# A change to a kernel

A Trainium2 kernel in Tile. Each change is traced through the code before it is run; then its result is given, and at the end why.

## The inputs

From the reference program:

~~~python
D_MODEL = 1024
BATCH = 1
SEQ = 512
DEPTH = 2
GRID_W = 64
CTX_LEN = 256
N_MIXERS = 4
HEAD_DIM = 64
ATTN_SCALE = HEAD_DIM ** -0.5
ROPE_THETA = 10000.0
NORM_EPS = 1e-6
Q_BLOCK = 128
N_MOD = 6
DA_HEADS = D_MODEL // (2 * HEAD_DIM)
NA_HEADS = D_MODEL // HEAD_DIM
NA_ROWS_MAX = 8
NA_COLS = 16
LRU_WIDTH = D_MODEL
LRU_BLOCK = 256
LRU_BLOCKS = LRU_WIDTH // LRU_BLOCK
LRU_CONV = 4
LRU_C = 8.0
GQA_Q_HEADS = D_MODEL // HEAD_DIM
GQA_KV_HEADS = GQA_Q_HEADS // 4
D_FF = 4 * D_MODEL
N_MIXERS_2 = 2
N_ATT_LAYERS = (DEPTH + 1) // 2
N_SSM_LAYERS = DEPTH // 2
ATT_HEADS = 16
ATT_KV_HEADS = 4
ATT_GROUP = ATT_HEADS // ATT_KV_HEADS
ATT_DIM = ATT_HEADS * HEAD_DIM
ATT_IN_DIM = ATT_DIM + 2 * ATT_KV_HEADS * HEAD_DIM
WINDOW = 128
BLOCK = 128
SPAN = BLOCK + 2 * WINDOW
ROPE_BASE = 10000.0
ROPE_AXIS_DIM = HEAD_DIM // 2
SSM_D_INNER = 2 * D_MODEL
SSM_HEAD_DIM = 64
SSM_HEADS = SSM_D_INNER // SSM_HEAD_DIM
SSM_GROUPS = 4
SSM_GROUP_HEADS = SSM_HEADS // SSM_GROUPS
def setup_inputs(seed=0):
    out = dict(first_inputs(seed))
    for name, value in second_inputs(seed + 1).items():
        if name != "x":
            out[name + "_2"] = value
    return out
def setup_inputs(seed=0):
    import zlib
    import numpy as np
    out = dict(_drawn_inputs(seed))
    spreads = {}
    factors = {'norm1_g': 8.0,
     'norm2_g': 4.361,
     'a_q_norm_g': 8.0,
     'a_k_norm_g': 8.0,
     'a_lambda_q1': 8.0,
     'a_lambda_k1': 8.0,
     'a_lambda_q2': 8.0,
     'a_lambda_k2': 8.0,
     'a_subln_g': 8.0,
     'b_q_norm_g': 8.0,
     'b_k_norm_g': 8.0,
     'b_rpb': 54.398,
     'ctx_2': 6.304,
     'c_ctx_2': 3.811,
     'b_mod_2': 3.087,
     'att_sink_2': 8.0,
     'ssm_conv_b_2': 8.0,
     'ssm_d_2': 8.0,
     'ssm_norm_g_2': 33.51}
    for name, (base, spread) in spreads.items():
        noise = np.random.default_rng([zlib.crc32(name.encode()), seed]).standard_normal(out[name].shape)
        drawn = base * np.exp(spread * noise) if base else spread * noise
        out[name] = jnp.asarray(drawn.astype(out[name].dtype))
    for name, factor in factors.items():
        out[name] = (out[name] * factor).astype(out[name].dtype)
    return out
~~~

## The kernel

This version passes the check below. Parts that the changes do not touch are left out, as marked.

~~~python
import math
from contextlib import ExitStack
import numpy as np
import concourse.bass as bass
from concourse import mybir
from concourse.masks import make_identity
F32 = mybir.dt.float32
F32R = mybir.dt.float32r
AF = mybir.ActivationFunctionType
ALU = mybir.AluOpType
AX = mybir.AxisListType
PSUM = bass.MemoryType.PSUM
D = 1024
KC = 8
TL = 512
TC = 256
NEG = -1.0e30
LAT = (0, 0, TL)
LA = (0, 0, 256)
LB = (0, 256, 256)
CTX = (1, 0, TC)
# ... lines 22 to 33 left out
def _w2(w):
    k = w.shape[0] // 512
    return np.ascontiguousarray(w.reshape(k, 4, 128, 2, 2, 256).transpose(0, 3, 2, 4, 1, 5))
def _wmod(w):
    return np.ascontiguousarray(w.reshape(KC, 128, 24, 256).transpose(2, 1, 0, 3))
def _rope_da():
    t = np.arange(TL)
    row, col = (t % 8).astype(np.float32), (t // 8).astype(np.float32)
# ... lines 42 to 49 left out
def _rope_gqa():
    t = np.arange(TL)
    row, col = (t // 64).astype(np.float32), (t % 64).astype(np.float32)
# ... lines 53 to 61 left out
NA_LO = (0, 0, 1, 2)
NA_HI = (2, 3, 4, 4)
NA_W = tuple(128 * (b - a) for a, b in zip(NA_LO, NA_HI))
def _na_bias(rpb):
# ... lines 66 to 68 left out
    cs = np.clip(c - 8, 0, 48)
# ... lines 70 to 85 left out
def _tri():
    i = np.arange(128)
    f = (i[:, None] <= i[None, :]).astype(np.float32)
    return np.ascontiguousarray(np.stack([f, f.T], 1))
def _rep(v):
    v = np.asarray(v).reshape(1, -1)
    return np.ascontiguousarray(np.repeat(v, 128, axis=0))
def pack(i):
    i = {k: _np(v) for k, v in i.items()}
    o = {}
    x = i["x"][0].reshape(8, 64, D).transpose(1, 0, 2).reshape(TL, D)
# ... lines 97 to 99 left out
    o["cv"] = np.ascontiguousarray(np.stack(
# ... lines 101 to 106 left out
    o["w2"] = np.stack([_w2(w) for w in (*i["w_mlp2"], *i["ff_w2_2"])])
    u = []
    for w in (i["a_w_qkv"][0], i["b_w_qkv"][0]):
        w = w.reshape(D, 3, 8, 128)
        u += [_wB(w[:, :, h].reshape(D, 384)) for h in range(8)]
# ... lines 112 to 118 left out
    o["subg"] = np.ascontiguousarray(i["a_subln_g"][0].reshape(128, 1))
    c, s = _rope_da()
    c2, s2 = _rope_gqa()
    o["rope"] = np.ascontiguousarray(np.stack([c, s, c2, s2], 1))
    o["nab"] = _na_bias(i["b_rpb"][0])
    o["gmask"] = _gqa_mask()
    o["sink"] = _rep(i["att_sink_2"][0])
    w = i["ssm_w_in_2"][0]
    z, xs, b, c = w[:, :2048], w[:, 2048:4096], w[:, 4096:4608], w[:, 4608:5120]
    cols = []
    for g in range(4):
        cols += [xs[:, 512 * g:512 * g + 512], b[:, 128 * g:128 * g + 128], c[:, 128 * g:128 * g + 128],
                 z[:, 512 * g:512 * g + 512]]
    o["ws"] = _wA(np.concatenate(cols, 1))
    o["wdt"] = np.ascontiguousarray(w[:, 5120:].reshape(KC, 128, 64).transpose(1, 0, 2))
    cw = np.concatenate([i["ssm_conv_w_2"][0], i["ssm_conv_b_2"]], 0)
    cw = _vec(cw, 24)
    order = [j for g in range(4) for j in (4 * g, 4 * g + 1, 4 * g + 2, 4 * g + 3, 16 + g, 20 + g)]
    o["conv"] = np.ascontiguousarray(cw[:, :, order].transpose(0, 2, 1))
    o["dtb"] = np.ascontiguousarray(i["ssm_dt_bias_2"][0].reshape(64, 1))
# ... lines 139 to 145 stand in the diff
    def __init__(self, tc, I, out, es):
        self.tc, self.nc, self.I, self.out = tc, tc.nc, I, out
        self.es = es
        pool = lambda name, bufs, **k: es.enter_context(tc.tile_pool(name=name, bufs=bufs, **k))
        self.cp = pool("const", 1)
        self.wp = pool("w", 1)
        self.xp = pool("x", KC)
        self.ap = pool("a", 2 * KC)
        self.np_ = pool("n", 1)
        self.sm = pool("small", 6)
        self.mm = pool("mm", 2, space=PSUM)
        self.tp = pool("tp", 2, space=PSUM)
        self.dram = pool("dram", 1, space=bass.MemoryType.DRAM)
        self.k = 0
        self.modT = {}
        self.modq = []
        self.turn = 0
    def nm(self, s="t"):
        self.k += 1
        return f"{s}{self.k}"
    def scope(self, name, bufs, **k):
        return self.tc.tile_pool(name=name, bufs=bufs, reuse_waits="tile", **k)
    def load(self, pool, key, shape=None, ap=None, eng=None):
        src = self.I[key] if ap is None else ap
        shape = list(src.shape) if shape is None else shape
        t = pool.tile(shape, F32, name=self.nm(key), tag=self.nm(key))
        (eng or self.nc.scalar).dma_start(t, src)
        return t
    def small(self, n=1, tag="sm"):
        return self.sm.tile([128, n], F32, name=self.nm("sm"), tag=f"{tag}{n}")
    def consts(self):
# ... lines 177 to 179 left out
        self.ident = cp.tile([128, 128], F32, name="ident")
        make_identity(nc, self.ident)
        self.ones = cp.tile([128, 128], F32, name="ones")
        nc.gpsimd.memset(self.ones, 1.0 / 1024.0)
        self.eps6 = cp.tile([128, 1], F32, name="eps6")
        nc.gpsimd.memset(self.eps6, 1e-6)
        self.eps5 = cp.tile([128, 1], F32, name="eps5")
        nc.gpsimd.memset(self.eps5, 1e-5)
        self.cv = self.load(cp, "cv")
        self.bmod = self.load(cp, "bmod")
        self.ng = self.load(cp, "ng")
        self.lng = self.load(cp, "lng")
# ... lines 192 to 196 left out
    def sigmoid(self, out, x, tmp):
        nc = self.nc
        nc.gpsimd.tensor_scalar(tmp, x, -80.0, None, op0=ALU.max)
        nc.scalar.activation(tmp, tmp, AF.Exp, scale=-1.0)
        nc.scalar.activation(tmp, tmp, AF.Ln, bias=1.0)
        nc.scalar.activation(out, tmp, AF.Exp, scale=-1.0)
    def mod_start(self, l):
        self.modT[l] = self.cp.tile([128, 48, 2], F32, name=f"modT{l}")
    def mod_piece(self, l, c):
        nc = self.nc
        with self.tc.high_priority():
            raw = self.wp.tile([128, KC, 256], F32, name=self.nm("wmod"), tag="wr", bufs=2)
# ... lines 209 to 215 left out
            row = self.np_.tile([128, 256], F32, name=self.nm("mrow"), tag="mrow", bufs=1)
            nc.scalar.copy(row, ps)
            pt = self.tp.tile([128, 256], F32, name=self.nm("mpt"), tag="tp")
# ... lines 219 to 229 left out
    def wload(self, src):
        nc = self.nc
        _, two, a, b = src.shape
        raw = self.wp.tile([128, two, a, b], F32, name=self.nm("wr"), tag="wr", bufs=2)
        nc.sync.dma_start(raw, src)
        r = []
        for s in range(two):
            hi = self.wp.tile([128, a, b], F32R, name=self.nm("wh"), tag="wh", bufs=4)
            lo = self.wp.tile([128, a, b], F32R, name=self.nm("wl"), tag="wl", bufs=4)
            nc.scalar.copy(hi, raw[:, s])
            nc.vector.tensor_sub(lo, raw[:, s], hi)
            r.append((hi, lo))
        self.pump()
        return r
    def mm3(self, ps, lh, ll, rh, rl, first, last):
        mm = self.nc.tensor.matmul
        mm(ps, lh, rh, start=first, stop=False)
        mm(ps, lh, rl, start=False, stop=False)
        mm(ps, ll, rh, start=False, stop=last)
# ... lines 249 to 251 left out
    def xtile(self, s):
        pool, n = (self.xp, TL) if s == 0 else (self.cxp, TC)
        return pool.tile([128, n], F32, name=self.nm("x"), tag=f"x{s}", bufs=KC)
# ... lines 255 to 266 left out
    def ntile(self, n):
        return self.np_.tile([128, n], F32, name=self.nm("n"), tag="n", bufs=4)
    def bcast(self, ap, n, last):
        return ap.unsqueeze(2).to_broadcast([128, n, last])
    def colsum(self, x, r, square):
        nc = self.nc
        _, o, n = r
        c = slice(o, o + n)
        acc = self.np_.tile([128, n], F32, name=self.nm("acc"), tag="acc", bufs=2)
# ... lines 276 to 287 left out
        ps = self.tp.tile([128, 512], F32, name=self.nm("nps"), tag="tp")
# ... lines 289 to 292 left out
        rs = self.np_.tile([128, n], F32, name=self.nm("rs"), tag="rs", bufs=2)
        nc.scalar.activation(rs, ps, AF.Ln, bias=eps)
        nc.scalar.activation(rs, rs, AF.Exp, scale=-0.5)
# ... lines 296 to 300 left out
        A = self.sm.tile([128, KC], F32, name=self.nm("A"), tag="A", bufs=6)
        nc.vector.scalar_tensor_tensor(A, self.mod(l, 3 * which + 1, s), 1.0, self.ng[:, l, which], op0=ALU.add, op1=ALU.mult)
        sh = self.mod(l, 3 * which, s)
        rs = self.rstd(self.colsum(x, r, True), n, self.eps6)
# ... lines 305 to 309 left out
    def gemm(self, pool, piece, a, r, nk, sub, cols):
        _, o, n = r
        t = slice(o, o + n)
        ps = pool.tile([128, 512], F32, name=self.nm("ps"), tag="mm")
        hi, lo = piece[sub]
        for k in range(nk):
            self.mm3(ps[:, :n], hi[:, k, cols], lo[:, k, cols], a[k][0][:, t], a[k][1][:, t], k == 0, k == nk - 1)
        return ps[:, :n]
    def add_gated(self, x, m, r, ps, g):
        c = slice(r[1], r[1] + r[2])
        self.nc.vector.scalar_tensor_tensor(x[r[0]][m][:, c], ps, g[:, m:m + 1], x[r[0]][m][:, c], op0=ALU.mult, op1=ALU.add)
    def mlp(self, l, x, a, head, tail, done=None):
# ... lines 322 to 324 left out
        H = slice(0, 128)
# ... lines 326 to 339 left out
                            h[s][k] = (hp.tile([128, w], F32R, name=self.nm("hh"), tag=f"hh{s}", bufs=8),
                                       hp.tile([128, w], F32R, name=self.nm("hl"), tag=f"hl{s}", bufs=8))
# ... lines 342 to 370 left out
        H = slice(0, 128)
# ... lines 372 to 391 left out
        nc.scalar.activation(y, y, AF.Exp, scale=-0.5)
# ... lines 393 to 397 left out
    def qkv_tile(self, pieces, a, i, c0=0):
        s, tok = (0, slice(i * 128, i * 128 + 128)) if i < 4 else (1, slice((i - 4) * 128, (i - 4) * 128 + 128))
        ps = self.mm.tile([128, 384], F32, name=self.nm("qkv"), tag="mm")
# ... lines 401 to 408 left out
        nb = len(pairs)
        for b0 in range(0, nb, 2):
            bs = range(b0, min(b0 + 2, nb))
            pt = self.tp.tile([128, len(bs), 2, 128], F32, name=self.nm("pt"), tag="tp")
# ... lines 413 to 421 left out
        mm = self.nc.tensor.matmul
        mm(out, q[0][rows, qc], k[0][rows, kc], start=True, stop=False)
        mm(out, q[0][rows, qc], k[1][rows, kc], start=False, stop=False)
        mm(out, q[1][rows, qc], k[0][rows, kc], start=False, stop=True)
# ... lines 426 to 455 left out
                    raw = p.tile([128, 2, 4, 64], F32, name=self.nm("raw"), tag="raw", bufs=2)
                    xc = p.tile([128, 2, 4, 64], F32, name=self.nm("xc"), tag="xc", bufs=2)
# ... lines 458 to 489 left out
                            S = sp.tile([128, 1024], F32, name=self.nm("S"), tag="s")
# ... lines 491 to 505 left out
                            pt = self.tp.tile([128, per, 128], F32, name=self.nm("pt"), tag="tp")
# ... lines 507 to 520 left out
                    pt = self.tp.tile([128, ng * 128], F32, name=self.nm("pt"), tag="tp")
# ... lines 522 to 529 left out
        nt = nk // 128
        S = S[:, 512 - w:768]
# ... lines 532 to 541 left out
        nc.scalar.activation(e, e if w else S, AF.Exp, bias=mx, accum_out=sums[:, 0:1])
# ... lines 543 to 550 left out
            pt = self.tp.tile([128, t1 - t0, 128], F32, name=self.nm("pt"), tag="tp")
# ... lines 552 to 557 left out
    def neighbourhood(self, a, o):
        nc, tc = self.nc, self.tc
        with self.scope("na", 1) as p, self.scope("nas", 2, space=PSUM) as sp:
# ... lines 561 to 568 left out
            for u in range(8):
# ... lines 570 to 575 left out
                    raw = p.tile([128, 2, nh, 64], F32, name=self.nm("raw"), tag="raw", bufs=2)
                    xc = p.tile([128, 2, nh, 64], F32, name=self.nm("xc"), tag="xc", bufs=2)
# ... lines 578 to 593 left out
                for qt in range(4):
# ... lines 595 to 599 left out
                    for m in range(2):
                        rows = slice(64 * m, 64 * m + 64)
                        S = sp.tile([128, 1024], F32, name=self.nm("S"), tag="s")
# ... lines 603 to 608 left out
    def gqa(self, a, o):
        nc, tc = self.nc, self.tc
        with self.scope("ga", 1) as p, self.scope("gas", 2, space=PSUM) as sp:
# ... lines 612 to 615 left out
            for g in range(4):
                pieces = [self.wload(self.I["wqkv"][16 + g, kh]) for kh in range(2)]
                V = p.tile([128, 6, 64], F32, name=self.nm("V"), tag="V", bufs=2)
                R = [[p.tile([128, 512], F32R, name=self.nm("R"), tag="r", bufs=5) for _ in range(2)] for _ in range(2)]
                A = [[p.tile([128, 768], F32R, name=self.nm("A"), tag="t", bufs=4) for _ in range(2)] for _ in range(2)]
                K = [p.tile([128, 768], F32R, name=self.nm("K"), tag="k", bufs=3) for _ in range(2)]
                for i0 in (0, 2, 4):
                    raw = p.tile([128, 2, 6, 64], F32, name=self.nm("raw"), tag="raw", bufs=2)
# ... lines 624 to 630 left out
                    if i0 < 4:
                        xc = p.tile([128, 2, 6, 64], F32, name=self.nm("xc"), tag="xc", bufs=1)
# ... lines 633 to 648 left out
                for qt in range(6):
                    q = slice(128 * qt, 128 * qt + 128)
                    lo, hi = (max(qt - 1, 0), min(qt + 2, 4)) if qt < 4 else (0, 0)
                    w = 128 * (hi - lo)
                    for pr in range(2):
                        pv = self.tp.tile([128, 128], F32, name=self.nm("pv"), tag="tp")
                        for hh in range(2):
                            rows = slice(64 * hh, 64 * hh + 64)
                            S = sp.tile([128, 1024], F32, name=self.nm("S"), tag="s")
# ... lines 658 to 660 left out
                            vs = [V[:, j] for j in [*range(lo, hi), 4, 5]]
                            h = 4 * g + 2 * pr + hh
                            self.soft_pv(p, S, w, self.gmask(mask, qt, w), sink[:, h:h + 1], vs, pv, hh)
                        s, c = (0, q) if qt < 4 else (1, slice(128 * (qt - 4), 128 * (qt - 4) + 128))
                        nc.scalar.copy(ots[s][pr][:, c], pv)
# ... lines 666 to 670 left out
    def layer_norm(self, x, r, l, which, a=None, ml=None, part=None, scale=None):
        nc = self.nc
        s, o, n = r
        c = slice(o, o + n)
        g, b = self.lng[:, l, 2 * which], self.lng[:, l, 2 * which + 1]
        col = lambda t, k: t[:, k:k + 1]
        if a is not None:
            Ag, Bs = (self.sm.tile([128, KC], F32, name=self.nm("A"), tag="A", bufs=6) for _ in range(2))
            sc, sh = self.mod(ml, part + 1, s), self.mod(ml, part, s)
            nc.vector.scalar_tensor_tensor(Ag, sc, 1.0, g, op0=ALU.add, op1=ALU.mult)
            nc.vector.scalar_tensor_tensor(Bs, sc, 1.0, b, op0=ALU.add, op1=ALU.mult)
            nc.vector.tensor_add(Bs, Bs, sh)
        if scale is not None:
            g2, b2 = (self.sm.tile([128, KC], F32, name=self.nm("A"), tag="A", bufs=6) for _ in range(2))
            nc.vector.tensor_scalar(g2, g, scale, None, op0=ALU.mult)
            nc.vector.tensor_scalar(b2, b, scale, None, op0=ALU.mult)
# ... lines 687 to 690 left out
        rs = self.rstd(self.colsum(x, r, True), n, self.eps5)
        for kc in range(KC):
            xk = x[kc][:, c]
            nc.vector.tensor_mul(xk, xk, rs)
            if a is not None:
                t = self.ntile(n)
                nc.scalar.activation(t, xk, AF.Identity, scale=col(Ag, kc), bias=col(Bs, kc))
                self.split(t, a[kc][0][:, c], a[kc][1][:, c])
        for kc in range(KC):
            xk = x[kc][:, c]
            (nc.vector if a is None else nc.gpsimd).tensor_scalar(xk, xk, col(g, kc), col(b, kc), op0=ALU.mult, op1=ALU.add)
    def mod2(self, x, a, r, l, part):
        nc = self.nc
        s, o, n = r
        c = slice(o, o + n)
        A = self.sm.tile([128, KC], F32, name=self.nm("A"), tag="A", bufs=6)
        nc.vector.tensor_scalar(A, self.mod(l, part + 1, s), 1.0, None, op0=ALU.add)
        sh = self.mod(l, part, s)
        for kc in range(KC):
# ... lines 710 to 784 stand in the diff
        w = self.conv[:, ci]
        nc.vector.tensor_scalar(out, raw[:, 0:n], w[:, 0:1], w[:, 5:6], op0=ALU.mult, op1=ALU.add)
        for j in range(1, 5):
            nc.vector.scalar_tensor_tensor(out, raw[:, j:j + n], w[:, j:j + 1], out, op0=ALU.mult, op1=ALU.add)
        t = self.ntile(n)
        self.sigmoid(t, out, t)
        nc.gpsimd.tensor_mul(out, out, t)
# ... lines 792 to 798 stand in the diff
        v = lambda t: t.rearrange("p (h d) -> p h d", h=8)
        self.S0 = self.dram.tile([4, 128, 2, 512], F32, name="S0")
        with self.scope("sc", 1) as p, self.scope("scp", 4, space=PSUM) as yp:
            for g in range(4):
                f = []
                for k in range(3):
# ... lines 805 to 812 stand in the diff
                Bt = p.tile([128, 2, 128], F32, name=self.nm("Bt"), tag="Bt", bufs=2)
                for i in range(2):
                    nc.tensor.transpose(pb[:, i], f[4][:, 128 * i:128 * i + 128], self.ident)
                nc.scalar.copy(Bt, pb)
                st = {}
                for i in range(2):
                    pt = self.tp.tile([128, 512], F32, name=self.nm("pt"), tag="tp")
                    for j in range(4):
                        nc.tensor.transpose(pt[:, 128 * j:128 * j + 128], f[j][:, 128 * i:128 * i + 128], self.ident)
                    for d in range(2):
                        xd = p.tile([128, 512], F32, name=self.nm("xd"), tag="xd", bufs=3)
                        nc.vector.tensor_mul(v(xd), v(pt), self.bcast(self.dtd[:, 4 + i, 32 * d + 8 * g:32 * d + 8 * g + 8], 8, 64))
                        ps = yp.tile([128, 512], F32, name=self.nm("st"), tag="y")
                        nc.tensor.matmul(ps, Bt[:, i], xd, start=True, stop=True)
                        st[i, d] = ps
                S = p.tile([128, 2, 512], F32, name=self.nm("S"), tag="S", bufs=2)
                for d, (i0, i1) in enumerate(((0, 1), (1, 0))):
                    t = p.tile([128, 512], F32, name=self.nm("s0"), tag="s0", bufs=2)
# ... lines 831 to 962 stand in the diff
    with ExitStack() as es:
        P = Prog(tc, I, out, es)
        P.consts()
        def dump(x):
            for s in x:
                for kc, t in enumerate(x[s]):
                    nc.sync.dma_start(dbg[:, kc, TL * s:TL * s + (TL, TC)[s]], t)
        cs = ExitStack()
        P.cxp = cs.enter_context(tc.tile_pool(name="cx", bufs=KC, side="right"))
        P.cap = cs.enter_context(tc.tile_pool(name="ca", bufs=2 * KC, side="right"))
        for l in range(4):
            P.mod_start(l)
        R3 = (LA, LB, CTX)
        def load_x(s, key):
            x = []
            for kc in range(KC):
                t = P.xtile(s)
                nc.scalar.dma_start(t, I[key][:, kc])
                x.append(t)
            return x
        def spill(x, s):
            d = P.dram.tile([128, KC, (TL, TC)[s]], F32, name=P.nm("spill"), tag=P.nm("spill"))
            for kc in range(KC):
                nc.sync.dma_start(d[:, kc], x[kc])
            def back():
                y = []
                for kc in range(KC):
                    t = P.xtile(s)
                    nc.sync.dma_start(t, d[:, kc])
                    y.append(t)
                return y
            return back
        def ops(*ss):
            return {s: P.operands(s) for s in ss}
        x = {0: load_x(0, "x"), 1: load_x(1, "ctx")}
        for c in (0, 4, 1, 5, 2, 6, 3, 7):
            P.mod_piece(0, c)
        P.modq = [(l, c) for l in range(4) for c in range(24) if l or c >= 8]
        a = ops(0, 1)
        for r in R3:
            P.rms_mod(x[r[0]], a[r[0]], r, 0, 0)
        o = {0: [], 1: []}
        P.diff_attention(a, o)
        a = {s: P.split_all(o[s], s) for s in o}
        x = {0: load_x(0, "x"), 1: load_x(1, "ctx")}
        a2 = {}
        def norm_after(l, which):
            def f(r):
                if r[0] not in a2:
# ... lines 1012 to 1019 left out
        a, a2 = a2, {}
# ... lines 1021 to 1025 left out
        a, a2 = a2, {}
        back = spill(x[0], 0)
        o = {0: []}
        P.neighbourhood(a, o)
        a = {0: P.split_all(o[0], 0)}
        x = {0: back()}
        P.out_proj(1, 1, x, a, (LA, LB), norm_after(1, 1))
        if stop == "xa1":
            dump(x)
            cs.close()
            return
        a, a2 = a2, {}
        ctx2 = load_x(1, "ctx2")
        P.mlp(1, x, a, (LA, LB), (LA, LB))
        for kc in range(KC):
            t = P.ntile(TL)
            nc.scalar.copy(t.rearrange("p (r c) -> p r c", r=8), x[0][kc].rearrange("p (c r) -> p r c", r=8))
            nc.vector.tensor_copy(x[0][kc], t)
        if stop == "l1":
            dump(x)
            cs.close()
# ... lines 1047 to 1049 left out
        for r in (CTX, LA, LB):
            P.mod2(x[r[0]], a[r[0]], r, 2, 0)
        back = {s: spill(x[s], s) for s in x}
        o = {0: [], 1: []}
        P.gqa(a, o)
        a = {s: P.split_all(o[s], s) for s in o}
        x = {s: back[s]() for s in back}
        for s in x:
            for t in x[s]:
                nc.gpsimd.tensor_scalar(t, t, ALPHA, None, op0=ALU.mult)
        def ln_after(l, which, ml, part, scale):
            def f(r):
                if r[0] not in a2:
                    a2[r[0]] = P.operands(r[0])
                P.layer_norm(x[r[0]], r, l, which, a2[r[0]], ml, part, scale)
            return f
        P.out_proj(2, 2, x, a, R3, ln_after(0, 0, 2, 3, ALPHA))
        if stop == "ha0":
            dump(x)
            cs.close()
            return
        a, a2 = a2, {}
        P.mlp(2, x, a, R3, (CTX, LA, LB), ln_after(0, 1, 3, 0, ALPHA))
        if stop == "h0":
            dump(x)
            cs.close()
# ... lines 1076 to 1089 stand in the diff
        a, a2 = a2, {}
        def last(r):
            P.layer_norm(x[0], r, 1, 1)
            for kc in range(KC):
                nc.sync.dma_start(out[:, kc, r[1]:r[1] + r[2]], x[0][kc][:, r[1]:r[1] + r[2]])
        P.mlp(3, x, a, (LA, LB), (LA, LB), last)
def kernel(**inputs):
    import concourse.bacc as _bacc
    import concourse.tile as _tile
    from concourse.bass_utils import run_bass_kernel_spmd as _run
    nc = _bacc.Bacc("TRN2", target_bir_lowering=False, num_devices=1)
    arrays = pack(inputs)
    I = {n: nc.dram_tensor(n, v.shape, F32, kind="ExternalInput").ap() for n, v in arrays.items()}
    out = nc.dram_tensor("out", (128, KC, TL), F32, kind="ExternalOutput").ap()
    with _tile.TileContext(nc) as tc:
        build(tc, I, out)
    r = _run(nc, [arrays], core_ids=[0])
    y = np.asarray(r.results[0]["out"])
    return np.ascontiguousarray(y.transpose(2, 1, 0).reshape(1, TL, D))
~~~

## The check

Each version is built for the chip and then run in the instruction-level simulator with its race detector on. The run must end, and the outputs must be finite and agree with the reference within bounds. A version can fail by a data race, a semaphore race, a deadlock, NaN or inf, wrong values, a read of memory that it has not written, or a refusal by the build. The simulator fills memory that was never written with NaN and refuses most reads of bytes that still belong to an earlier tile. Tile gives a tile its slot at its first write; tiles of one tag take their slots in the order in which the code first writes them, while other ready work may be reordered; a deadlock over slots is found when the kernel is built. The race detector takes semaphore waits and drains, with what follows from them, as order. Queue order serves between TensorE's matmuls and transposes, except in the row-tile case below; on another engine it does not order a compute instruction's write after an earlier compute instruction's read, whatever the distance. It also counts as data races, when nothing orders them, two engines on one PSUM bank and 32-partition quadrant, reads included; two matmuls from different row tiles of one tiling mode into one bank and quadrant; and two Pool instructions in which different Q7 cores both read or both write the same 16 partitions, the cores being counted from each operand's start partition. A wait on an engine's compute instruction covers its earlier compute instructions. Most reads of SBUF or PSUM bytes last written under another tensor's name are refused, padding included.

## Change 1, to the kernel above

~~~diff
--- before.py
+++ after.py
@@ -139,7 +139,8 @@
     o["alog"] = _rep(i["ssm_a_log_2"][0])
     o["dskip"] = _vec(np.repeat(i["ssm_d_2"][0], 64), 16)
     o["sng"] = _vec(i["ssm_norm_g_2"][0], 16)
-    o["wso"] = _w2(i["ssm_w_out_2"][0])
+    o["wso"] = np.ascontiguousarray(
+        i["ssm_w_out_2"][0].reshape(2, 2, 4, 128, 4, 256).transpose(4, 0, 3, 1, 2, 5))
     o["tri"] = _tri()
     return o
 class Prog:
@@ -710,75 +711,86 @@
             t = self.ntile(n)
             nc.scalar.activation(t, x[kc][:, c], AF.Identity, scale=A[:, kc:kc + 1], bias=sh[:, kc:kc + 1])
             self.split(t, a[kc][0][:, c], a[kc][1][:, c])
-    def ssm_dt(self, p, a):
+    def ssm_consts(self, p, q):
         nc = self.nc
         big = lambda name: p.tile([128, 6, 64], F32, name=name)
-        self.DT, self.Acs, self.dtd, self.eTot = big("DT"), big("Acs"), big("dtd"), big("eTot")
+        self.dtd, self.eTot, self.nb = big("dtd"), big("eTot"), p.tile([128, 4, 64], F32, name="nb")
         self.tri = self.load(p, "tri")
         self.conv = self.load(p, "conv")
         self.dsk = self.load(p, "dskip")
         self.sng = self.load(p, "sng")
-        with self.scope("dt", 1) as q:
-            raw = self.load(q, "wdt")
-            dtb = self.load(q, "dtb")
-            an = self.load(q, "alog")
-            hi = q.tile([128, KC, 64], F32R, name="dth")
-            lo = q.tile([128, KC, 64], F32R, name="dtl")
-            nc.scalar.copy(hi, raw)
-            nc.vector.tensor_sub(lo, raw, hi)
-            one = q.tile([128, 128], F32, name="one")
-            nc.gpsimd.memset(one, 1.0)
-            nc.scalar.activation(an, an, AF.Exp)
-            dtT = q.tile([64, 768], F32, name="dtT")
-            for s, o, n in ((0, 0, TL), (1, TL, TC)):
-                ps = self.mm.tile([128, 512], F32, name=self.nm("ps"), tag="mm")
-                for k in range(KC):
-                    self.mm3(ps[:64, :n], hi[:, k], lo[:, k], a[s][k][0], a[s][k][1], k == 0, k == KC - 1)
-                nc.scalar.activation(dtT[:, o:o + n], ps[:64, :n], AF.Identity, bias=dtb)
-            pt = self.tp.tile([128, 6, 64], F32, name=self.nm("pt"), tag="tp")
-            for i in range(6):
-                nc.tensor.transpose(pt[:, i], dtT[:, 128 * i:128 * i + 128], self.ident[:64, :64])
-            t, e, u, v = (q.tile([128, 6, 64], F32, name=f"sp{k}") for k in range(4))
-            nc.vector.tensor_copy(t, pt)
-            nc.scalar.activation(e, t, AF.Abs)
-            nc.scalar.activation(e, e, AF.Exp, scale=-1.0)
-            nc.vector.tensor_scalar(u, e, 2.0, None, op0=ALU.add)
-            nc.vector.reciprocal(u, u)
-            nc.vector.tensor_mul(e, e, u)
-            nc.vector.tensor_mul(u, e, e)
-            nc.vector.tensor_scalar(v, u, 1.0 / 17.0, None, op0=ALU.mult)
-            for k in (15, 13, 11, 9, 7, 5, 3):
-                nc.vector.scalar_tensor_tensor(v, v, 1.0 / k, u, op0=ALU.add, op1=ALU.mult)
-            nc.vector.scalar_tensor_tensor(v, v, 1.0, e, op0=ALU.add, op1=ALU.mult)
-            nc.vector.tensor_scalar(t, t, 0.0, None, op0=ALU.max)
-            nc.vector.scalar_tensor_tensor(self.DT, v, 2.0, t, op0=ALU.mult, op1=ALU.add)
-            A = t
-            nc.vector.scalar_tensor_tensor(A, self.DT, -1.0, an.unsqueeze(1).to_broadcast([128, 6, 64]), op0=ALU.mult, op1=ALU.mult)
-            pa = self.tp.tile([128, 6, 64], F32, name=self.nm("pa"), tag="tp")
-            pt = self.tp.tile([128, 6, 64], F32, name=self.nm("pt"), tag="tp")
-            for i in range(6):
-                for d in range(2):
-                    c = slice(32 * d, 32 * d + 32)
-                    nc.tensor.matmul(pa[:, i, c], self.tri[:, d], A[:, i, c], start=True, stop=True)
-                nc.tensor.matmul(pt[:, i], one, A[:, i], start=True, stop=True)
-            nc.scalar.copy(self.Acs, pa)
-            nc.scalar.activation(self.eTot, pt, AF.Exp)
-            nc.vector.tensor_sub(v, pt, self.Acs)
-            nc.scalar.activation(v, v, AF.Exp)
-            nc.vector.tensor_mul(self.dtd, v, self.DT)
-            pr = self.tp.tile([64, 512], F32, name=self.nm("pr"), tag="tp")
-            for i in range(4):
-                for d in range(2):
-                    nc.tensor.matmul(pr[32 * d:32 * d + 32, 128 * i:128 * i + 128], A[:, i, 32 * d:32 * d + 32], self.tri[:, d],
-                                     start=True, stop=True, tile_position=(0, 32 * d))
-            rw = q.tile([64, 2, 512], F32, name="rw")
-            nc.scalar.copy(rw[:, 0], pr)
-            nc.scalar.activation(rw[:, 1], pr, AF.Exp)
-            self.rows = self.dram.tile([64, 2, 512], F32, name="rows")
-            nc.sync.dma_start(self.rows, rw)
+        raw = self.load(q, "wdt")
+        self.dtb = self.load(q, "dtb")
+        self.an = self.load(q, "alog")
+        hi = q.tile([128, KC, 64], F32R, name="dth")
+        lo = q.tile([128, KC, 64], F32R, name="dtl")
+        nc.scalar.copy(hi, raw)
+        nc.vector.tensor_sub(lo, raw, hi)
+        self.wdt = (hi, lo)
+        self.one = q.tile([128, 128], F32, name="one")
+        nc.gpsimd.memset(self.one, 1.0)
+        nc.scalar.activation(self.an, self.an, AF.Exp)
+        self.rows = self.dram.tile([2, 32, 2, 512], F32, name="rows")
+    def ssm_dt(self, q, a, s):
+        nc = self.nc
+        i0, nt = ((0, 4), (4, 2))[s]
+        n = 128 * nt
+        ts = slice(i0, i0 + nt)
+        hi, lo = self.wdt
+        dtT = q.tile([64, n], F32, name=self.nm("dtT"), tag="dtT", bufs=1)
+        ps = self.mm.tile([128, 512], F32, name=self.nm("ps"), tag="mm")
+        for k in range(KC):
+            self.mm3(ps[:64, :n], hi[:, k], lo[:, k], a[k][0], a[k][1], k == 0, k == KC - 1)
+        nc.scalar.activation(dtT, ps[:64, :n], AF.Identity, bias=self.dtb)
+        pt = self.tp.tile([128, nt, 64], F32, name=self.nm("pt"), tag="tp")
+        for i in range(nt):
+            nc.tensor.transpose(pt[:, i], dtT[:, 128 * i:128 * i + 128], self.ident[:64, :64])
+        t, e, u, v, dt, acs = (q.tile([128, nt, 64], F32, name=self.nm("sp"), tag=f"sp{k}", bufs=1) for k in range(6))
+        nc.vector.tensor_copy(t, pt)
+        nc.scalar.activation(e, t, AF.Abs)
+        nc.scalar.activation(e, e, AF.Exp, scale=-1.0)
+        nc.vector.tensor_scalar(u, e, 2.0, None, op0=ALU.add)
+        nc.vector.reciprocal(u, u)
+        nc.vector.tensor_mul(e, e, u)
+        nc.vector.tensor_mul(u, e, e)
+        nc.vector.tensor_scalar(v, u, 1.0 / 17.0, None, op0=ALU.mult)
+        for k in (15, 13, 11, 9, 7, 5, 3):
+            nc.vector.scalar_tensor_tensor(v, v, 1.0 / k, u, op0=ALU.add, op1=ALU.mult)
+        nc.vector.scalar_tensor_tensor(v, v, 1.0, e, op0=ALU.add, op1=ALU.mult)
+        nc.vector.tensor_scalar(t, t, 0.0, None, op0=ALU.max)
+        nc.vector.scalar_tensor_tensor(dt, v, 2.0, t, op0=ALU.mult, op1=ALU.add)
+        A = t
+        nc.vector.scalar_tensor_tensor(A, dt, -1.0, self.an.unsqueeze(1).to_broadcast([128, nt, 64]), op0=ALU.mult, op1=ALU.mult)
+        pa = self.tp.tile([128, nt, 64], F32, name=self.nm("pa"), tag="tp")
+        pt = self.tp.tile([128, nt, 64], F32, name=self.nm("pt"), tag="tp")
+        for i in range(nt):
+            for d in range(2):
+                c = slice(32 * d, 32 * d + 32)
+                nc.tensor.matmul(pa[:, i, c], self.tri[:, d], A[:, i, c], start=True, stop=True)
+            nc.tensor.matmul(pt[:, i], self.one, A[:, i], start=True, stop=True)
+        nc.scalar.copy(acs, pa)
+        nc.scalar.activation(self.eTot[:, ts], pt, AF.Exp)
+        nc.vector.tensor_sub(v, pt, acs)
+        nc.scalar.activation(v, v, AF.Exp)
+        nc.vector.tensor_mul(self.dtd[:, ts], v, dt)
+        if s:
+            return
+        nc.vector.tensor_scalar(dt, dt, 1.2e-38, None, op0=ALU.max)
+        nc.scalar.activation(dt, dt, AF.Ln)
+        nc.vector.tensor_sub(self.nb, dt, acs)
+        pr = self.tp.tile([64, 512], F32, name=self.nm("pr"), tag="tp")
+        for i in range(4):
+            for d in range(2):
+                nc.tensor.matmul(pr[32 * d:32 * d + 32, 128 * i:128 * i + 128], A[:, i, 32 * d:32 * d + 32], self.tri[:, d],
+                                 start=True, stop=True, tile_position=(0, 32 * d))
+        rw = q.tile([64, 2, 512], F32, name="rw")
+        nc.scalar.copy(rw[:, 0], pr)
+        nc.scalar.activation(rw[:, 1], pr, AF.Exp)
+        for d in range(2):
+            nc.sync.dma_start(self.rows[:, :, d].rearrange("k h t -> h k t"), rw[32 * d:32 * d + 32])
     def conv_silu(self, pool, out, ps, n, ci):
         nc = self.nc
-        raw = pool.tile([128, 516], F32, name=self.nm("raw"), tag="craw", bufs=1)
+        raw = pool.tile([128, n + 4], F32, name=self.nm("raw"), tag="craw", bufs=2)
         nc.gpsimd.memset(raw[:, 0:2], 0.0)
         nc.gpsimd.memset(raw[:, n + 2:n + 4], 0.0)
         nc.scalar.copy(raw[:, 2:n + 2], ps)
@@ -792,7 +804,7 @@
     def state(self, out, prev, e, ps):
         nc = self.nc
         v = lambda t: t.rearrange("p (h d) -> p h d", h=8)
-        nc.vector.tensor_mul(v(out), v(prev), self.bcast(e, 8, 64))
+        nc.gpsimd.tensor_mul(v(out), v(prev), self.bcast(e, 8, 64))
         nc.vector.tensor_add(out, out, ps)
     def ssm_ctx(self, a):
         nc = self.nc
@@ -805,8 +817,8 @@
                     src = self.I["ws"][5 * g + k]
                     piece = self.wload(src if k < 2 else src[:, 0:1])
                     for j in range(2 if k < 2 else 1):
-                        ps = self.gemm(self.mm, piece, a[1], CTX, KC, j, slice(0, 128))
-                        t = p.tile([128, TC], F32, name=self.nm("xc"), tag="xc", bufs=7)
+                        ps = self.gemm(self.mm, piece, a, CTX, KC, j, slice(0, 128))
+                        t = p.tile([128, TC], F32, name=self.nm("xc"), tag="xc", bufs=10)
                         self.conv_silu(p, t, ps, TC, 6 * g + 2 * k + j)
                         f.append(t)
                 pb = self.tp.tile([128, 2, 128], F32, name=self.nm("pb"), tag="tp")
@@ -831,132 +843,143 @@
                     nc.scalar.copy(t, st[i0, d])
                     self.state(S[:, d], t, self.eTot[:, 4 + i1, 32 * d + 8 * g:32 * d + 8 * g + 8], st[i1, d])
                 nc.sync.dma_start(self.S0[g], S)
-    def ssm_lat(self, a, x, l):
+    def ssm_front(self, p, a, g):
+        nc = self.nc
+        H = slice(0, 128)
+        y = p.tile([128, 4, TL], F32, name=self.nm("y"), tag="y", bufs=2)
+        f = [y[:, j] for j in range(4)] + [p.tile([128, TL], F32, name=self.nm("bc"), tag="bc", bufs=4) for _ in range(2)]
+        for k in (2, 0, 1):
+            piece = self.wload(self.I["ws"][5 * g + k])
+            for j in range(2):
+                ps = self.gemm(self.mm, piece, a, LAT, KC, j, H)
+                self.conv_silu(p, f[2 * k + j], ps, TL, 6 * g + 2 * k + j)
+        zs = []
+        for k in range(2):
+            piece = self.wload(self.I["ws"][5 * g + 3 + k])
+            for j in range(2):
+                ps = self.gemm(self.mm, piece, a, LAT, KC, j, H)
+                z, t = p.tile([128, TL], F32, name=self.nm("z"), tag="z", bufs=6), self.ntile(TL)
+                nc.scalar.copy(z, ps)
+                self.sigmoid(t, z, t)
+                nc.gpsimd.tensor_mul(z, z, t)
+                zs.append(z)
+        return y, f[4], f[5], zs
+    def ssm_scan(self, p, yp, g, y, BT, CT, zs):
         nc = self.nc
         v = lambda t: t.rearrange("p (h d) -> p h d", h=8)
+        Bt = p.tile([128, 4, 128], F32, name=self.nm("Bt"), tag="Bt", bufs=1)
+        G = p.tile([128, 2, 4, 128], F32, name=self.nm("G"), tag="G", bufs=1)
+        pb = self.tp.tile([128, 4, 128], F32, name=self.nm("pb"), tag="tp")
+        pg = yp.tile([128, 4, 128], F32, name=self.nm("pg"), tag="y")
+        for i in range(4):
+            c = slice(128 * i, 128 * i + 128)
+            nc.tensor.transpose(pb[:, i], BT[:, c], self.ident)
+            nc.tensor.matmul(pg[:, i], BT[:, c], CT[:, c], start=True, stop=True)
+        nc.scalar.copy(Bt, pb)
+        for d in range(2):
+            nc.vector.tensor_mul(G[:, d], pg, self.tri[:, d].unsqueeze(1).to_broadcast([128, 4, 128]))
+        xt = p.tile([128, 4, 512], F32, name=self.nm("xt"), tag="xt", bufs=1)
+        for i in range(4):
+            pt = self.tp.tile([128, 512], F32, name=self.nm("pt"), tag="tp")
+            for j in range(4):
+                nc.tensor.transpose(pt[:, 128 * j:128 * j + 128], y[:, j, 128 * i:128 * i + 128], self.ident)
+            nc.scalar.copy(xt[:, i], pt)
+        S = {}
+        order = ((0, 1, 2, 3), (3, 2, 1, 0))
+        hs = lambda d: slice(32 * d + 8 * g, 32 * d + 8 * g + 8)
+        for d in range(2):
+            S[d, order[d][0]] = s = self.xtile(0)
+            nc.sync.dma_start(s, self.S0[g, :, d])
+        for k in range(3):
+            for d in range(2):
+                i = order[d][k]
+                xd = p.tile([128, 512], F32, name=self.nm("xd"), tag="xd", bufs=2)
+                nc.gpsimd.tensor_mul(v(xd), v(xt[:, i]), self.bcast(self.dtd[:, i, hs(d)], 8, 64))
+                ps = yp.tile([128, 512], F32, name=self.nm("st"), tag="y")
+                nc.tensor.matmul(ps, Bt[:, i], xd, start=True, stop=True)
+                S[d, order[d][k + 1]] = t = self.xtile(0)
+                self.state(t, S[d, i], self.eTot[:, i, hs(d)], ps)
+        acc = p.tile([128, TL], F32, name=self.nm("acc"), tag="acc", bufs=1)
+        for pr in range(4):
+            h0 = 8 * g + 2 * pr
+            fc = slice(128 * pr, 128 * pr + 128)
+            yd = yp.tile([128, 4, 128], F32, name=self.nm("yd"), tag="y")
+            for hh in range(2):
+                M = p.tile([128, 2, 4, 128], F32, name=self.nm("M"), tag="M", bufs=3)
+                nc.sync.dma_start(M.rearrange("p d a b -> p (d a b)"),
+                                  self.rows[0, h0 + hh].rearrange("d t -> (d t)").partition_broadcast(128))
+                nbv = self.nb.rearrange("p c (d h) -> p d c h", d=2)[:, :, :, h0 + hh]
+                nc.gpsimd.tensor_tensor(M, M, nbv.unsqueeze(3).to_broadcast([128, 2, 4, 128]), op=ALU.add)
+                nc.scalar.activation(M, M, AF.Exp)
+                nc.vector.scalar_tensor_tensor(M, M, 3.0e38, G, op0=ALU.min, op1=ALU.mult)
+                nc.vector.tensor_add(M[:, 0], M[:, 0], M[:, 1])
+                for c in range(4):
+                    nc.tensor.matmul(yd[64 * hh:64 * hh + 64, c], xt[:, c, 128 * pr + 64 * hh:128 * pr + 64 * hh + 64], M[:, 0, c],
+                                     start=True, stop=True, tile_position=(0, 64 * hh))
+            yk = y[:, pr]
+            nc.vector.scalar_tensor_tensor(yk, yk, self.dsk[:, 4 * g + pr:4 * g + pr + 1], yd.rearrange("p a b -> p (a b)"),
+                                           op0=ALU.mult, op1=ALU.add)
+            er = p.tile([128, 2, 512], F32, name=self.nm("er"), tag="er", bufs=2)
+            for hh in range(2):
+                nc.sync.dma_start(er[64 * hh:64 * hh + 64].rearrange("p d t -> p (d t)"),
+                                  self.rows[1, h0 + hh].rearrange("d t -> (d t)").partition_broadcast(64))
+            for d in range(2):
+                yo = yp.tile([128, 512], F32, name=self.nm("yo"), tag="y")
+                for c in range(4):
+                    cs = slice(128 * c, 128 * c + 128)
+                    nc.tensor.matmul(yo[:, cs], S[d, c][:, fc], CT[:, cs], start=True, stop=True)
+                nc.vector.tensor_mul(er[:, d], yo, er[:, d])
+                nc.gpsimd.tensor_add(yk, yk, er[:, d])
+            nc.vector.tensor_mul(yk, yk, zs[pr])
+            if pr:
+                t = self.ntile(TL)
+                nc.scalar.activation(t, yk, AF.Square)
+                nc.vector.tensor_add(acc, acc, t)
+            else:
+                nc.scalar.activation(acc, yk, AF.Square)
+        ps = self.tp.tile([128, 512], F32, name=self.nm("nps"), tag="tp")
+        nc.tensor.matmul(ps, self.ones, acc, start=True, stop=True)
+        rs = self.ntile(TL)
+        nc.scalar.activation(rs, ps, AF.Ln, bias=self.eps5, scale=2.0)
+        nc.scalar.activation(rs, rs, AF.Exp, scale=-0.5)
+        nc.vector.tensor_mul(y, y, rs.unsqueeze(1).to_broadcast([128, 4, TL]))
+        nc.sync.dma_start(self.yn[g], y)
+    def ssm_lat(self, a):
+        self.yn = self.dram.tile([4, 128, 4, TL], F32, name="yn")
+        with self.scope("sl", 1) as p, self.scope("slp", 4, space=PSUM) as yp:
+            f = self.ssm_front(p, a, 0)
+            for g in range(4):
+                nxt = self.ssm_front(p, a, g + 1) if g < 3 else None
+                self.ssm_scan(p, yp, g, *f)
+                f = nxt
+    def ssm_out(self, l, x, tail, done):
+        nc = self.nc
         gate = self.mod(l, 2, 0)
-        PE = {mybir.EngineType.PE}
-        with self.scope("sl", 1) as p, self.scope("slp", 4, space=PSUM) as yp:
+        with self.scope("sw", 1) as p, self.scope("swp", 4, space=PSUM) as pp:
+            ya = []
             for g in range(4):
-                f = []
-                for k in range(3):
-                    piece = self.wload(self.I["ws"][5 * g + k])
-                    for j in range(2):
-                        ps = self.gemm(self.mm, piece, a, LAT, KC, j, slice(0, 128))
-                        t = p.tile([128, TL], F32, name=self.nm("xs"), tag="xs" if k < 2 else "bc", bufs=5 if k < 2 else 2)
-                        self.conv_silu(p, t, ps, TL, 6 * g + 2 * k + j)
-                        f.append(t)
-                BT, CT = f[4], f[5]
-                Bt = p.tile([128, 4, 128], F32, name=self.nm("Bt"), tag="Bt", bufs=1)
-                pb = self.tp.tile([128, 4, 128], F32, name=self.nm("pb"), tag="tp")
-                pg = yp.tile([128, 4, 128], F32, name=self.nm("pg"), tag="y")
-                for i in range(4):
-                    c = slice(128 * i, 128 * i + 128)
-                    nc.tensor.transpose(pb[:, i], BT[:, c], self.ident)
-                    nc.tensor.matmul(pg[:, i], BT[:, c], CT[:, c], start=True, stop=True)
-                nc.scalar.copy(Bt, pb)
-                G = []
-                for d in range(2):
-                    t = p.tile([128, 4, 128], F32, name=self.nm("G"), tag="G", bufs=2)
-                    nc.vector.tensor_mul(t, pg, self.tri[:, d].unsqueeze(1).to_broadcast([128, 4, 128]))
-                    G.append(t)
-                xt = p.tile([128, 4, 512], F32, name=self.nm("xt"), tag="xt", bufs=1)
-                for i in range(4):
-                    pt = self.tp.tile([128, 512], F32, name=self.nm("pt"), tag="tp")
-                    for j in range(4):
-                        nc.tensor.transpose(pt[:, 128 * j:128 * j + 128], f[j][:, 128 * i:128 * i + 128], self.ident)
-                    nc.scalar.copy(xt[:, i], pt)
-                S = {}
-                for d, order in enumerate(((0, 1, 2, 3), (3, 2, 1, 0))):
-                    hs = slice(32 * d + 8 * g, 32 * d + 8 * g + 8)
-                    s = p.tile([128, 512], F32, name=self.nm("S"), tag="S", bufs=8)
-                    nc.sync.dma_start(s, self.S0[g, :, d])
-                    S[d, order[0]] = s
-                    for k in range(3):
-                        i = order[k]
-                        xd = p.tile([128, 512], F32, name=self.nm("xd"), tag="xd", bufs=2)
-                        nc.gpsimd.tensor_mul(v(xd), v(xt[:, i]), self.bcast(self.dtd[:, i, hs], 8, 64))
-                        ps = yp.tile([128, 512], F32, name=self.nm("st"), tag="y")
-                        nc.tensor.matmul(ps, Bt[:, i], xd, start=True, stop=True)
-                        t = p.tile([128, 512], F32, name=self.nm("S"), tag="S", bufs=8)
-                        self.state(t, S[d, i], self.eTot[:, i, hs], ps)
-                        S[d, order[k + 1]] = t
-                ys = []
-                acc = p.tile([128, TL], F32, name=self.nm("acc"), tag="acc", bufs=1)
-                for pr in range(4):
-                    h0 = 8 * g + 2 * pr
-                    fc = slice(128 * pr, 128 * pr + 128)
-                    xdt = []
-                    for d in range(2):
-                        t = p.tile([128, 4, 2, 64], F32, name=self.nm("xt"), tag="xdt", bufs=3)
-                        nc.gpsimd.tensor_mul(t, xt[:, :, fc].rearrange("p i (h d) -> p i h d", h=2),
-                                             self.DT[:, 0:4, 32 * d + h0:32 * d + h0 + 2].unsqueeze(3).to_broadcast([128, 4, 2, 64]))
-                        xdt.append(t)
-                    yd = yp.tile([128, 4, 128], F32, name=self.nm("yd"), tag="y")
-                    for hh in range(2):
-                        M = []
-                        for d in range(2):
-                            row = 32 * d + h0 + hh
-                            t = p.tile([128, 4, 128], F32, name=self.nm("M"), tag="M", bufs=3)
-                            nc.sync.dma_start(t.rearrange("p a b -> p (a b)"), self.rows[row, 0].partition_broadcast(128))
-                            for c in range(4):
-                                nc.vector.tensor_scalar(t[:, c], t[:, c], self.Acs[:, c, row:row + 1], 0.0, op0=ALU.subtract, op1=ALU.min)
-                            nc.scalar.activation(t, t, AF.Exp)
-                            nc.vector.tensor_mul(t, t, G[d])
-                            M.append(t)
-                        with self.tc.manual_schedule(engines=PE):
-                            for c in range(4):
-                                for d in range(2):
-                                    nc.tensor.matmul(yd[64 * hh:64 * hh + 64, c], xdt[d][:, c, hh], M[d][:, c], start=d == 0, stop=d == 1,
-                                                     tile_position=(0, 64 * hh))
-                    y = f[pr]
-                    nc.vector.scalar_tensor_tensor(y, y, self.dsk[:, 4 * g + pr:4 * g + pr + 1], yd.rearrange("p a b -> p (a b)"),
-                                                   op0=ALU.mult, op1=ALU.add)
-                    for d in range(2):
-                        yo = yp.tile([128, 512], F32, name=self.nm("yo"), tag="y")
-                        for c in range(4):
-                            cs = slice(128 * c, 128 * c + 128)
-                            nc.tensor.matmul(yo[:, cs], S[d, c][:, fc], CT[:, cs], start=True, stop=True)
-                        er = p.tile([128, 512], F32, name=self.nm("er"), tag="er", bufs=2)
-                        for hh in range(2):
-                            nc.sync.dma_start(er[64 * hh:64 * hh + 64], self.rows[32 * d + h0 + hh, 1].partition_broadcast(64))
-                        nc.vector.tensor_mul(er, yo, er)
-                        nc.gpsimd.tensor_add(y, y, er)
-                    if pr % 2 == 0:
-                        zp = self.wload(self.I["ws"][5 * g + 3 + pr // 2])
-                    ps = self.gemm(self.mm, zp, a, LAT, KC, pr % 2, slice(0, 128))
-                    zt, t = self.ntile(TL), self.ntile(TL)
-                    nc.scalar.copy(zt, ps)
-                    self.sigmoid(t, zt, t)
-                    nc.gpsimd.tensor_mul(zt, zt, t)
-                    nc.vector.tensor_mul(y, y, zt)
-                    t = self.ntile(TL)
-                    if pr:
-                        nc.scalar.activation(t, y, AF.Square)
-                        nc.vector.tensor_add(acc, acc, t)
-                    else:
-                        nc.scalar.activation(acc, y, AF.Square)
-                    ys.append(y)
-                ps = self.tp.tile([128, 512], F32, name=self.nm("nps"), tag="tp")
-                nc.tensor.matmul(ps, self.ones, acc, start=True, stop=True)
-                rs = self.ntile(TL)
-                nc.scalar.activation(rs, ps, AF.Ln, bias=self.eps5, scale=2.0)
-                nc.scalar.activation(rs, rs, AF.Exp, scale=-0.5)
-                ya = []
-                for pr in range(4):
-                    y = ys[pr]
-                    gn = self.sng[:, 4 * g + pr:4 * g + pr + 1]
-                    nc.vector.tensor_mul(y, y, rs)
-                    hi = p.tile([128, TL], F32R, name=self.nm("yh"), tag="yh", bufs=4)
-                    lo = p.tile([128, TL], F32R, name=self.nm("yl"), tag="yl", bufs=4)
+                for k in range(4):
+                    y = p.tile([128, TL], F32, name=self.nm("yr"), tag="yr", bufs=4)
+                    nc.sync.dma_start(y, self.yn[g, :, k])
+                    gn = self.sng[:, 4 * g + k:4 * g + k + 1]
+                    hi = p.tile([128, TL], F32R, name=self.nm("yh"), tag="yh", bufs=16)
+                    lo = p.tile([128, TL], F32R, name=self.nm("yl"), tag="yl", bufs=16)
                     nc.scalar.activation(hi, y, AF.Copy, scale=gn)
                     nc.vector.scalar_tensor_tensor(lo, y, gn, hi.bitcast(F32), op0=ALU.mult, op1=ALU.subtract)
                     ya.append((hi, lo))
-                pieces = [self.wload(self.I["wso"][g, mh]) for mh in range(2)]
-                for m in range(KC):
-                    mh, q = divmod(m, 4)
-                    ps = self.gemm(self.mm, pieces[mh], ya, LAT, 4, q // 2, slice(128 * (q % 2), 128 * (q % 2) + 128))
-                    nc.vector.scalar_tensor_tensor(x[m], ps, gate[:, m:m + 1], x[m], op0=ALU.mult, op1=ALU.add)
+            for mp in range(4):
+                pieces = sum((self.wload(self.I["wso"][mp, kh]) for kh in range(2)), [])
+                for r in (tail if mp == 3 else (LAT,)):
+                    c = slice(r[1], r[1] + r[2])
+                    for j in range(2):
+                        cols = slice(128 * j, 128 * j + 128)
+                        ps = pp.tile([128, 512], F32, name=self.nm("ps"), tag="mm")
+                        for k in range(16):
+                            hi, lo = pieces[k // 4]
+                            self.mm3(ps[:, :r[2]], hi[:, k % 4, cols], lo[:, k % 4, cols], ya[k][0][:, c], ya[k][1][:, c], k == 0, k == 15)
+                        self.add_gated(x, 2 * mp + j, r, ps[:, :r[2]], gate)
+                    if mp == 3:
+                        done(r)
 def build(tc, I, out, stop=None, dbg=None):
     nc = tc.nc
     ALPHA = 2.0 ** 0.5
@@ -1076,14 +1099,17 @@
             return
         a, a2 = a2, {}
         with P.scope("so", 1) as so:
-            P.ssm_dt(so, a)
-            P.ssm_ctx(a)
+            back = spill(x[0], 0)
+            with P.scope("dt", 1) as q:
+                P.ssm_consts(so, q)
+                for s in (1, 0):
+                    P.ssm_dt(q, a[s], s)
+            P.ssm_ctx(a[1])
             cs.close()
-            x = {0: x[0]}
-            P.ssm_lat(a[0], x[0], 3)
-        a2 = {}
-        for r in (LA, LB):
-            ln_after(1, 0, 3, 3, ALPHA)(r)
+            P.ssm_lat(a[0])
+            x = {0: back()}
+            a2 = {}
+            P.ssm_out(3, x, (LA, LB), ln_after(1, 0, 3, 3, ALPHA))
         if stop == "ha1":
             dump(x)
             return
~~~

### Trace

1. Hunks in order.
   - `pack`: `wso` becomes [4, 2, 128, 2, 4, 256].
   - `ssm_consts`/`ssm_dt`: split, one call per stream. Tags `dtT` and `sp0`..`sp5` (bufs=1), new `nb` [128,4,64], `rows` [2,32,2,512] in DRAM; `DT` and `Acs` go.
   - `conv_silu`: `craw` is n+4 wide, bufs=2.
   - `state`: the multiply moves to Pool.
   - `ssm_ctx`: takes `a[1]` directly, `xc` bufs 10.
   - `ssm_lat`: becomes `ssm_front` (tags `y` 2, `bc` 4, `z` 6), `ssm_scan` (one `M` for both directions, states in tag `x0`) and DRAM `yn`.
   - `ssm_out`: new, tags `yr`, `yh`, `yl`, four PSUM slots.
   - `build`: `x[0]` is spilled and brought back after the scan.

2. `wso`. The row of `w_out` is 1024a+512b+128c+p and its column 256·mp+m. `transpose(4, 0, 3, 1, 2, 5)` gives [mp, a, p, b, c, m]. `wload` on `[mp, kh]` sees [128,2,4,256] and yields two pairs, so `pieces` has four. At k=0 it is `pieces[0]`, block 0; at k=9 `pieces[2]`, block 1, row 1024+128; at k=15 row 1920. `ya[k]` is feature block 4g+k', the same numbering. Four `wh` and four `wl` slots hold the four pairs exactly.

3. `ssm_dt`, calls s=1 then s=0. The second call's `sp` tiles wait for the first call's readers, all earlier in the code. s=1 writes `eTot[:, 4:6]` and `dtd[:, 4:6]` and returns; s=0 writes 0:4, `nb` and `rows`. The context scan reads only 4+i and the latent scan only 0..3, so every slice has its writer. `dt` is floored at 1.2e-38 before `Ln`, so `nb` has no -inf.

4. `rows`. The source `rw[32 * d:32 * d + 32]` is [32,2,512]; the destination `[:, :, d]` turned to h k t is [32,2,512]. The two stores fill d=0 and d=1. The reader `self.rows[0, h0 + hh]` is [2,512], contiguous, 1024 elements broadcast into `M` viewed as [128,1024]. `er` takes k=1 in two 64-partition halves before its multiply reads it.

5. `M` algebra. On partition s, free (d,c,t), the load gives Acs_t and `nbv` adds ln dt_s − Acs_s. `nbv` is [128,2,4] with strides 32 and 64, widened by a zero step: three free dims, all SBUF, on Pool. Hence exp gives dt_s·exp(Acs_t − Acs_s), the factor once in `xdt`. `G` masks by direction, and `M[:, 0] + M[:, 1]` replaces the two-matmul sum. The values agree.

6. Is overflow a fault? The old code held the exponent at `min 0.0`; now the masked half has a positive exponent and `Exp` may reach +inf. `3.0e38, G, op0=ALU.min, op1=ALU.mult` makes that 3e38, and `G` is exactly 0 there because it is `pg` times 0 from `tri`. The product is 0, not NaN. On the kept half the exponent is at most about ln dt, so nothing is clipped. A finite-only test on intermediates would meet the inf. The check asks for finite outputs, so this remains a small doubt, dependent on `ssm_a_log` values that are not printed.

7. `yd` without the manual schedule. Each matmul has `start=True, stop=True`; none accumulates. The Trainium skill's PSUM page says `first_mm` clears bits and not data, over the written quadrants, so four column blocks survive one another. `tile_position=(0, 64 * hh)` gives one full-height row tile and two column tiles on disjoint quadrants; queue order serves on TensorE. The removed schedule enclosed start/stop pairs that no longer exist.

8. `conv_silu`: taps reach `raw[:, 4:4+n]`; columns 0:2, 2:n+2 and n+2:n+4 are all written. With `f[2 * k + j]`, k=2 fills `bc` with B and C, at conv index 6g+4+j, matching `order`. `y[:, j]` gets all four slices before the transposes.

9. Slots, since front(g+1) precedes scan(g). Front(0) writes z0..z3, front(1) z4..z7. z6 needs z0's slot, whose last read is `tensor_mul(yk, yk, zs[pr])` at pr=0 of scan(0), later in the code. Does anything before that read wait on z6? The `n` tag is the candidate: z6's `t` is first written from z6, and scan(0)'s `n` tiles queue behind it. At pr=0 the branch writes `acc`, with no `ntile`. z7 needs z1, read at pr=1 before `t = self.ntile(TL)`. So both are freed before any scan `n` tile is needed. Five `z` slots would have closed a cycle at z7 through z2, read at pr=2 after pr=1's `ntile`; six do not.

10. The same for the middle and last groups. z10 takes z4's slot, freed at pr=0 of scan(1); z11 takes z5's at pr=1; z14 and z15 likewise in scan(2). z8 and z9 use z2 and z3, freed in scan(0), earlier in code. `y` of group 2 waits for group 0's `yn` store, also earlier; `bc` holds two groups. Scan uses `tp` and `y` PSUM, not `mm`, so a held z gemm output does not block it.

11. States in tag `x0`. Two loads plus six updates are eight tiles in eight slots. The spill reads `x[0]` before; no later line reads the old tiles. Scan(1)'s states wait for scan(0)'s `yo` matmuls. `back()` then takes the slots, and `x` is rebound before `ln_after` reads it. With mp=3, both columns of r are added before `done(r)`, so all eight chunks of LA are complete, then LB.

12. `state` on Pool: `prev` is an SBUF state or `t` copied from PSUM, `e` is `eTot` in SBUF, `out` SBUF; the PSUM operand `ps` stays with Vector. The skill's rule that GpSimd cannot touch PSUM holds. Pool operands start at partition 0 and cores keep their own partitions.

13. Space. PSUM is mm 2 + tp 2 + four in whichever scope is open, eight banks; `slp` closes before `swp`. SBUF in `sl`: y 16, bc 8, z 12, craw 4, Bt 2, G 4, xt 8, xd 4, acc 2, M 12, er 8, about 80 KiB, against about 84 for the old tags. `sw` is 8+32+32=72. `so` loses 3 KiB and gains 1. `sc` grows by about 3 KiB but is far smaller than `sl`, even beside `cx` and `ca` (24 KiB). Room follows.

14. `yn[g]` is [128,4,512], stored from `y` after the normalising multiply; `yn[g, :, k]` is read in `sw` under the same DRAM tile. The gain is applied there by `gn`, and the mean uses 1/1024 with `scale=2.0`, i.e. 512 features.

15. Weighing. No certain fault stands. The riskiest new access is z6/z7's slot wait, closed by pr=0 writing `acc` instead of an `ntile`. The remaining doubt is the inf out of `Exp`, clipped by `ALU.min` before it meets a zero. The forecast is a pass.

Verdict before the run: it passes the check (chance of passing: 75 in 100).

### Result

The version produced NaN or inf.

~~~text
NonfiniteError: dt.float32@M6153_31859_set:[[1024, 128], [1, 1024]]_acted has 21603 nonfinite elements, 16.481781005859375%
~~~

## Trying a fix

Step 6 raised this fault as a doubt. The message's `M6153` is an `M` tile, 128 partitions by 1024 elements; `_acted` fits `Exp`. Its 21603 nonfinite elements, 16.48 percent of 131072, must be prevented before `Exp`, since `ALU.min` acts after it.

~~~diff
--- before.py
+++ after.py
@@ -911,4 +911,5 @@
                 nbv = self.nb.rearrange("p c (d h) -> p d c h", d=2)[:, :, :, h0 + hh]
                 nc.gpsimd.tensor_tensor(M, M, nbv.unsqueeze(3).to_broadcast([128, 2, 4, 128]), op=ALU.add)
+                nc.vector.tensor_scalar(M, M, 80.0, None, op0=ALU.min)
                 nc.scalar.activation(M, M, AF.Exp)
                 nc.vector.scalar_tensor_tensor(M, M, 3.0e38, G, op0=ALU.min, op1=ALU.mult)
~~~

With the exponent capped at 80, `Exp` gives at most about 5.5e34, which is finite, and the masked zeros of `G` remove it. Kept exponents are near or below ln dt, far under 80, so values stay. The added Vector instruction works in place and takes no slot or space. The main risk is a later fault in the scan or `ssm_out` that the stop hid. Chance of passing: 84 in 100.

The patched version passed the check.

The run confirms that a bound ahead of `Exp` clears the reported inf, and no later fault in the scan or `ssm_out` shows; the patched version was not run on a chip. The patch removes the inf at its source. By the code's arithmetic the masked products end as zero with or without it, so it changes the intermediate that the check inspects and not the outputs. It gives up no part of the change, at the price of one more Vector instruction per `M`. Behind the new bound, `3.0e38` in the next Vector line no longer clips anything and could go.

## Why change 1 failed

The deciding rule is the check's: an inf on the way fails, even where later lines remove it, as the message confirms by reporting an intermediate. Before the change, `op0=ALU.subtract, op1=ALU.min` with 0.0 bounded the exponent first.

A chip would likely be unharmed: by the code, min turns inf into 3e38, and times zero that is 0. The ScalarE page lists +Inf as exp's result for a +Inf input.

The trace in hindsight. Step 6 went wrong in its weighing, and step 15 repeated it. Step 6 reached the exact spot, then assumed that "The check asks for finite outputs" and left a small doubt. The check also lists "NaN or inf" among the failures without limiting it to outputs.

The size of the exponent could have been suspected from the print: the removed line bounded it by `0.0`, and the new line puts `3.0e38` after the exponential, a limit that is only useful if `Exp` comes near or past the fp32 maximum. The masked half accumulates up to 127 steps of dt times A.

The arithmetic of steps 5 and 6 on the final product holds: the masked entries end as zero. The slot trace in steps 9 to 11 and the space sums in step 13 agree with the pass of the patched version, whose one added line leaves those slots alone. Step 9's aside that five `z` slots would have closed a cycle is not shown: z2's read at pr=2 uses nothing that pr=1's `ntile` holds, and other ready work may be reordered.

To carry over. When a change moves a clamp from before an exponential to after it, bound the exponent on the masked entries too: where the check watches intermediates, an inf that a later min and zero mask would remove still fails.
